# A change to a kernel

A Trainium2 kernel in Tile. Each change is traced through the code before it is run; then its result is given, and at the end why.

## The inputs

From the reference program:

~~~python
D_MODEL = 1024
BATCH = 1
SEQ = 512
DEPTH = 2
CHUNK = 64
N_EVEN = (DEPTH + 1) // 2
N_ODD = DEPTH // 2
D_FF = 2816
DEEPNORM_ALPHA = (2 * DEPTH) ** 0.25
DEEPNORM_BETA = (8 * DEPTH) ** -0.25
LN_EPS = 1e-5
NEG_INF = -1e30
ATT_HEAD_DIM = 64
ATT_WIDTH = 3 * D_MODEL // 4
ATT_HEADS = ATT_WIDTH // ATT_HEAD_DIM
N_PREV_CHUNKS = 8
N_BAND = N_PREV_CHUNKS + 1
REL_CLIP = 128
SSM_WIDTH = D_MODEL - ATT_WIDTH
SSM_GROUP = 16
SSM_GROUPS = SSM_WIDTH // SSM_GROUP
SSM_STATE = 64
DT_MIN = 1e-3
DT_MAX = 1e-1
POOL_WINDOWS = (2, 4, 8, 16)
POOL_WIDTH = D_MODEL // 2
POOL_GROUP = POOL_WIDTH // len(POOL_WINDOWS)
SGU_WIDTH = D_MODEL - POOL_WIDTH
SGU_CHUNK = 128
SGU_HEADS = 4
SGU_HEAD_DIM = SGU_WIDTH // SGU_HEADS
AB_IN = 3 * ATT_WIDTH + SSM_WIDTH
CD_IN = POOL_WIDTH + 2 * SGU_WIDTH
kernel_name = 'hybrid_chunk_causal_encoder'
_first_inputs = setup_inputs
_narrow_inputs = setup_inputs
~~~

The reference program's inputs, by name, type and shape:

~~~text
x: float32 [1, 512, 1024]
ln_g: float32 [2, 3, 1024]
ln_b: float32 [2, 3, 1024]
ffn_w_gate: float32 [2, 2, 1024, 2816]
ffn_w_up: float32 [2, 2, 1024, 2816]
ffn_w_down: float32 [2, 2, 2816, 1024]
ab_w_in: float32 [1, 1024, 2560]
ab_w_out: float32 [1, 1024, 1024]
att_rel_bias: float32 [1, 12, 257]
ssm_a_re: float32 [1, 16, 64]
ssm_a_im: float32 [1, 16, 64]
ssm_log_dt: float32 [1, 16]
ssm_b_re: float32 [1, 16, 64, 16]
ssm_b_im: float32 [1, 16, 64, 16]
ssm_c_re: float32 [1, 16, 16, 64]
ssm_c_im: float32 [1, 16, 16, 64]
ssm_d: float32 [1, 256]
ssm_w_glu: float32 [1, 256, 256]
ssm_b_glu: float32 [1, 256]
cd_w_in: float32 [1, 1024, 1536]
cd_w_out: float32 [1, 1024, 1024]
pool_w: float32 [1, 4, 128, 128]
pool_scale: float32 [1, 512]
sgu_ln_g: float32 [1, 512]
sgu_ln_b: float32 [1, 512]
sgu_w_s: float32 [1, 4, 128, 128]
sgu_b_s: float32 [1, 4, 128]
~~~

## The kernel

This version passes the check below. Parts that the changes do not touch are left out, as marked.

~~~python
import math
from contextlib import contextmanager
from functools import partial
import concourse.bass as bass
import concourse.tile as tile
from concourse import mybir
from concourse.masks import make_identity
from concourse._compat import with_exitstack
F32 = mybir.dt.float32
F32R = mybir.dt.float32r
I32 = mybir.dt.int32
AF = mybir.ActivationFunctionType
ALU = mybir.AluOpType
P = 128
SEQ = 512
D = 1024
NT = SEQ // P
NK = D // P
DFF = 2816
NF = DFF // P
HEADS = 12
NPAIR = HEADS // 2
AW = 768
G = 16
GH = 16
SCH = 8
NC = SEQ // SCH
ALPHA = float(4 ** 0.25)
EPS = 1e-5
RAW = 4
LATE = 3
NEG = -1e30
GELU_C = math.sqrt(2.0 / math.pi)
QSLOTS = 9
S5STEPS = (0, 4, 2, 1, 1, 1, 1)
NSLOTS = 14
MAGIC = 12582912.0
# ... lines 38 to 43 left out
class Trunk:
    def __init__(self, ctx, tc):
        self.tc = tc
        self.nc = tc.nc
        self.const = ctx.enter_context(tc.tile_pool(name="const", bufs=1))
        self.ident = self.const.tile([P, P], F32, name="ident")
        make_identity(self.nc, self.ident)
        self.cst = self.const.tile([P, 2], F32, name="cst")
        self.nc.gpsimd.memset(self.cst[:, 0:1], -0.5)
        self.nc.gpsimd.memset(self.cst[:, 1:2], -1.0 / D)
        self.xp = ctx.enter_context(tc.tile_pool(name="xp", bufs=1))
        self.xh = self.xp.tile([P, NK, SEQ], F32R, name="xh")
        self.xl = self.xp.tile([P, NK, SEQ], F32R, name="xl")
        self.w = ctx.enter_context(tc.tile_pool(name="w", bufs=5))
        self.sm = ctx.enter_context(tc.tile_pool(name="sm", bufs=4))
        self.ps = ctx.enter_context(tc.tile_pool(name="psum", bufs=8, space=bass.MemoryType.PSUM))
        self.pending = []
        self.got, self.coming = [], []
        self.dram = ctx.enter_context(tc.tile_pool(name="dram", bufs=1, space=bass.MemoryType.DRAM))
    @contextmanager
    def as_written(self, *engines):
        ins = self.nc.cur_bb.bb.instructions
        last = ins[-1]
        yield
        start = next(k for k in reversed(range(len(ins))) if ins[k] is last) + 1
        info = mybir.DependencyInfo(mybir.DependencyClass.NoSync, mybir.DependencyReason.DATA)
        for e in engines:
            todo = [i for i in ins[start:] if i.engine == e]
            for a, b in zip(todo, todo[1:]):
                self.tc.add_manual_dep(b, a.name, info, reason="as_written")
    def bank(self):
        return self.ps.tile([P, 512], F32, tag="ps", name="ps")
    def split(self, src, hi, lo, scale=1.0):
        nc = self.nc
        nc.scalar.activation(out=hi, in_=src, func=AF.Copy, scale=scale)
        if isinstance(scale, float) and scale == 1.0:
            nc.vector.tensor_tensor(out=lo, in0=src, in1=hi.bitcast(F32), op=ALU.subtract)
        else:
            nc.vector.scalar_tensor_tensor(out=lo, in0=src, scalar=scale, in1=hi.bitcast(F32),
                                           op0=ALU.mult, op1=ALU.subtract)
    def load(self, ap, shape):
        if self.got:
            return self.got.pop(0)
        return self.halves(self.fetch(ap, shape), shape)
    def fetch(self, ap, shape):
        raw = self.w.tile([P] + shape, F32, tag="raw", name="raw", bufs=RAW)
        self.nc.sync.dma_start(raw, ap)
        return raw
    def halves(self, raw, shape):
        hi = self.w.tile([P] + shape, F32R, tag="whi", name="whi")
        lo = self.w.tile([P] + shape, F32R, tag="wlo", name="wlo")
        self.split(raw, hi, lo)
        return hi, lo
    def load_next(self):
        if self.coming:
            self.got, got = [], self.got
            got.append(self.load(*self.coming.pop(0)))
            self.got = got
    def mm3(self, ps, ah, al, bh, bl, start, stop, onto=False):
        mm = partial(self.nc.tensor.matmul, skip_group_check=onto)
        mm(ps, ah, bh, start=start, stop=False)
        mm(ps, ah, bl, start=False, stop=False)
        mm(ps, al, bh, start=False, stop=stop)
    def to_xt(self, t, src):
        for h in range(2):
            p = self.bank()
            for j in range(4):
                k = 4 * h + j
                self.nc.tensor.transpose(p[:, j * P:(j + 1) * P], src[:, k * P:(k + 1) * P], self.ident)
            pv = p.rearrange("p (j c) -> p j c", j=4)
            self.split(pv, self.xh[:, 4 * h:4 * h + 4, t * P:(t + 1) * P],
                       self.xl[:, 4 * h:4 * h + 4, t * P:(t + 1) * P])
    def rstd(self, var, scale, eps):
        nc = self.nc
        v = self.sm.tile([P, 2], F32, name="rs")
        nc.gpsimd.tensor_scalar(out=v[:, 0:1], in0=var, scalar1=scale, scalar2=eps, op0=ALU.mult, op1=ALU.add)
        nc.gpsimd.tensor_tensor(out=v[:, 1:2], in0=v[:, 0:1], in1=self.cst[:, 0:1], op=ALU.pow)
        return v[:, 1:2]
    def ln_params(self, g_ap, b_ap):
        g = self.w.tile([P, D], F32, tag="raw", name="lng", bufs=RAW)
        b = self.w.tile([P, D], F32, tag="raw", name="lnb", bufs=RAW)
        self.nc.sync.dma_start(g, g_ap.partition_broadcast(P))
        self.nc.sync.dma_start(b, b_ap.partition_broadcast(P))
        return g, b
    def ln_tile(self, t, z, p0, p1, yscale, g, b, out=None, spill=None):
        s = self.sm.tile([P, 6], F32, name="st")
        for h, p in enumerate((p0, p1)):
            self.add_to(z[:, h * 512:(h + 1) * 512], p, yscale, s[:, h:h + 1])
        self.ln_rest(t, z, s, (p0, p1), g, b, out, spill)
    def add_to(self, zz, p, scale, total=None):
        self.nc.vector.scalar_tensor_tensor(out=zz, in0=p, scalar=scale, in1=zz, op0=ALU.mult, op1=ALU.add,
                                            **({} if total is None else {"accum_out": total}))
    def ln_rest(self, t, z, s, junk, g, b, out=None, spill=None):
        nc = self.nc
        nmu = s[:, 2:3]
        nc.vector.scalar_tensor_tensor(out=nmu, in0=s[:, 0:1], scalar=s[:, 1:2], in1=self.cst[:, 1:2],
                                       op0=ALU.add, op1=ALU.mult)
        for h, p in enumerate(junk):
            nc.scalar.activation(out=p, in_=z[:, h * 512:(h + 1) * 512], func=AF.Square, bias=nmu,
                                 accum_out=s[:, 3 + h:4 + h])
        n = self.w.tile([P, D], F32, tag="zf", name="zf", bufs=2)
        nc.vector.scalar_tensor_tensor(out=n, in0=z, scalar=nmu, in1=g, op0=ALU.add, op1=ALU.mult)
        nc.gpsimd.tensor_tensor(out=s[:, 5:6], in0=s[:, 3:4], in1=s[:, 4:5], op=ALU.add)
        rs = self.rstd(s[:, 5:6], 1.0 / D, EPS)
        if out is not None:
            for h in range(2):
                c = slice(h * 512, h * 512 + 512)
                nc.vector.scalar_tensor_tensor(out=n[:, c], in0=n[:, c], scalar=rs, in1=b[:, c], op0=ALU.mult, op1=ALU.add)
                nc.sync.dma_start(out[:, c], n[:, c])
            return
        nc.vector.scalar_tensor_tensor(out=n, in0=n, scalar=rs, in1=b, op0=ALU.mult, op1=ALU.add)
        def finish():
            self.to_xt(t, n)
            if spill is not None:
                nc.scalar.activation(out=n, in_=n, func=AF.Copy, scale=ALPHA)
                nc.sync.dma_start(spill[t], n)
            else:
                nc.scalar.activation(out=z, in_=n, func=AF.Copy, scale=ALPHA)
        self.pending.append(finish)
    def flush(self, keep=0):
        while len(self.pending) > keep:
            self.pending.pop(0)()
    def cols(self, bks, stat, a=0, b=SEQ):
        for k in range(NK):
            for bk, f in bks:
                hi, lo = stat(k, f)
                self.mm3(bk[:, a:b], hi, lo, self.xh[:, k, a:b], self.xl[:, k, a:b], k == 0, k == NK - 1)
    def load_x(self, x, xt):
        raw = []
        for t in range(NT):
            self.nc.sync.dma_start(xt[t], x[t * P:(t + 1) * P])
            if t < 2:
                raw.append(self.fetch(*self.coming[t]))
        with self.as_written(mybir.EngineType.Activation, mybir.EngineType.DVE):
            for t in range(2):
                self.to_xt(t, xt[t])
                self.got.append(self.halves(raw[t], self.coming[t][1]))
        for t in range(2, NT):
            self.pending.append(lambda t=t: self.to_xt(t, xt[t]))
    def ffn(self, xt, wg, wu, wd, g_ap, b_ap, out=None, spill=None, fetch=None, side=None, res=4):
        nc, tc = self.nc, self.tc
        with tc.tile_pool(name="act", bufs=1, reuse_waits="tile") as ap, \
                tc.tile_pool(name="at", bufs=2, reuse_waits="tile") as at:
            late = LATE if side is not None else 0
            early = NF - 2 * late
            act = [ap.tile([P, 2, SEQ], F32R, name=f"act{f}") for f in range(early)]
            steps = iter(())
            with self.as_written(*([mybir.EngineType.PE] if late else [])):
                for fg in range(NF // 2):
                    if fg == 1 and late:
                        steps = side([ap.tile([P, 2048], F32R if i == LATE - 1 else F32, tag=f"late{i}", name=f"side{i}")
# ... lines 195 to 198 left out
                    if 2 * fg >= early:
                        a = ap.tile([P, 2, 2, SEQ], F32R, tag=f"late{fg - early // 2}", name="actl")
# ... lines 201 to 217 left out
                    for f in range(2):
                        th = at.tile([P, SEQ], F32, name="th")
# ... lines 220 to 227 left out
            def down(F, t, hi, lo, hs=(0, 1)):
                for h in hs:
                    self.mm3(bk[t][h], act[F][:, 0, t * P:t * P + P], act[F][:, 1, t * P:t * P + P],
                             hi[:, h * 512:h * 512 + 512], lo[:, h * 512:h * 512 + 512],
                             F == 0, F == NF - 1)
            for F in range(NF - res):
                hi, lo = self.load(wd[F * P:F * P + P], [D])
                for t in range(NT):
                    down(F, t, hi, lo)
            kept = [self.load(wd[F * P:F * P + P], [D]) for F in range(NF - res, NF)]
            g, b = self.ln_params(g_ap, b_ap)
            for t in range(NT):
                for h in range(2):
                    for r in range(res):
                        down(NF - res + r, t, *kept[r], hs=(h,))
                    self.flush(1)
                if t >= NT - 2:
                    self.load_next()
                self.ln_tile(t, xt[t], bk[t][0], bk[t][1], 0.25, g, b,
                             None if out is None else out[t * P:(t + 1) * P], spill)
    def ffn7(self, xt, wg, wu, wd, g_ap, b_ap, out=None, fetch=None, groups=(4, 4), res=4):
        nc, tc = self.nc, self.tc
        tt = nc.vector.tensor_tensor
        wv = wd.rearrange("(j two p) d -> two p j d", two=2, p=P)
        b11, b12, b21, b22 = (wv[i][:, :, c:c + 512] for i in range(2) for c in (0, 512))
        first = [sum(groups[:i]) for i in range(len(groups) + 1)]
        n7 = first[-1]
        with tc.tile_pool(name="act", bufs=1, reuse_waits="tile") as ap, \
                tc.tile_pool(name="at", bufs=2, reuse_waits="tile") as at:
            slots = {}
            def slot():
                return ap.tile([P, 2, 7, 256], F32R, tag="sl", name="sl", bufs=max(groups))
            def up(fg):
                bk, jobs = {}, []
                for m, W in enumerate((wg, wu)):
                    Wv = W.rearrange("(k p) f -> p k f", p=P)
                    for f in range(2):
                        bk[m, f] = self.bank()
# ... lines 266 to 279 left out
                else:
                    hb = at.tile([P, 8, 256], F32, name="hb")
                for f in range(2):
                    th = at.tile([P, SEQ], F32, name="th")
# ... lines 284 to 300 left out
                self.split(hb[:, 0:7], sl[:, 0], sl[:, 1])
            def part(b, banks, js, w, start, stop, onto=False):
                hi, lo = w
                for i, j in enumerate(js):
                    for t in range(2):
                        c = slice(t * P, t * P + P)
                        self.mm3(banks[t], slots[j][:, 0, b, c], slots[j][:, 1, b, c], hi[:, i], lo[:, i],
                                 start and i == 0, stop and i == len(js) - 1, onto)
            def down(gi):
                js = list(range(first[gi], first[gi + 1]))
                units = [js[i:i + 2] for i in range(0, len(js), 2)]
                Y, Z, X, V = ([self.bank() for _ in range(2)] for _ in range(4))
                def take(banks, half, col, scale):
                    for t in range(2):
                        self.add_to(xt[2 * half + t][:, col * 512:col * 512 + 512], banks[t], scale)
                held = []
                for u in units:
                    shape, rows = [len(u), 512], slice(u[0], u[-1] + 1)
                    at_end = u is units[0], u is units[-1]
                    w11, w12 = (ap.tile([P] + shape, F32, tag=n, name=n, bufs=2) for n in ("b11", "b12"))
# ... lines 321 to 326 left out
                    t1 = self.w.tile([P] + shape, F32, tag="raw", name="raw", bufs=RAW)
# ... lines 328 to 360 left out
            def rest(F, t, hi, lo, hs=(0, 1)):
                for h in hs:
                    self.mm3(bk[t][h], slots[F][0][:, t * P:t * P + P], slots[F][1][:, t * P:t * P + P],
                             hi[:, h * 512:h * 512 + 512], lo[:, h * 512:h * 512 + 512],
                             F == 2 * n7, F == NF - 1)
# ... lines 366 to 372 left out
            for t in range(NT):
# ... lines 374 to 379 left out
                self.ln_tile(t, xt[t], bk[t][0], bk[t][1], 0.25, g, b,
                             None if out is None else out[t * P:(t + 1) * P])
    def out_proj(self, W, stat, order, get_z, g_ap, b_ap, spill=None):
        Wv = W.rearrange("(c p) d -> p c d", p=P)
        groups = [order[i:i + 2] for i in range(0, 8, 2)]
        res = {}
        ba = []
        def part(bk, t, c, h, hi, lo, i):
            sh, sl = stat[c]
            self.mm3(bk, sh[:, t * P:t * P + P], sl[:, t * P:t * P + P], hi, lo, i == 0, i == 7)
        def fetch(grp, h):
            raw = Wv[:, grp[0]:grp[1] + 1, h * 512:h * 512 + 512]
            return self.load(raw, [2, 512])
# ... lines 393 to 417 left out
    def gelu2(self, y, out, tmp):
        nc = self.nc
        nc.scalar.activation(out=tmp, in_=y, func=AF.Square)
        nc.vector.tensor_scalar(out=tmp, in0=tmp, scalar1=0.044715, scalar2=1.0, op0=ALU.mult, op1=ALU.add)
        nc.vector.tensor_tensor(out=tmp, in0=tmp, in1=y, op=ALU.mult)
        nc.scalar.activation(out=tmp, in_=tmp, func=AF.Tanh, scale=GELU_C)
        nc.vector.scalar_tensor_tensor(out=out, in0=tmp, scalar=1.0, in1=y, op0=ALU.add, op1=ALU.mult)
# ... lines 425 to 439 left out
    def s5_prepare(self, pk_ap, slots):
        nc = self.nc
        c = self.const
        self.mag8 = c.tile([P, G], F32, name="mag8")
        self.bg = c.tile([P, 2], F32, name="bglu")
        self.s5d = {n: self.dram.tile([P, G * P], F32, name="s5" + n) for n in ("bh", "bl", "ch", "cl", "th", "tl")}
        self.s5r = [self.dram.tile([P, G * NC], F32, name=f"s5r{i}") for i in range(2)]
        self.us_d = self.dram.tile([SEQ, G * GH], F32, name="us_d")
        tt, ts, stt = nc.vector.tensor_tensor, nc.vector.tensor_scalar, nc.vector.scalar_tensor_tensor
        free = [[t, 0] for t in slots[:-1]]
        def take(*shape):
            n = math.prod(shape)
            for f in free:
                if f[1] + n <= 2048:
                    v = f[0][:, f[1]:f[1] + n]
                    f[1] += n
                    names = "abc"[:len(shape)]
                    return v if len(shape) == 1 else v.rearrange(
                        f"p ({' '.join(names)}) -> p {' '.join(names)}", **dict(zip(names, shape)))
            raise ValueError("no room")
# ... lines 460 to 470 left out
        def unit(cn, sn):
            tt(out=t1, in0=cn, in1=cn, op=ALU.mult)
            tt(out=t2, in0=sn, in1=sn, op=ALU.mult)
            tt(out=t1, in0=t1, in1=t2, op=ALU.add)
            ts(out=t1, in0=t1, scalar1=-0.5, scalar2=1.5, op0=ALU.mult, op1=ALU.add)
            tt(out=cn, in0=cn, in1=t1, op=ALU.mult)
            tt(out=sn, in0=sn, in1=t1, op=ALU.mult)
# ... lines 478 to 492 left out
        def horner(out, coefs):
            ts(out=out, in0=x2, scalar1=coefs[0], scalar2=None, op0=ALU.mult)
            for cf in coefs[1:]:
                stt(out=out, in0=out, scalar=cf, in1=x2, op0=ALU.add, op1=ALU.mult)
# ... lines 497 to 506 left out
        PR = take(G, SCH + 1)
        PI = take(G, SCH + 1)
# ... lines 509 to 514 left out
        def double(R, I, lo, n, a, b):
            r0, i0 = R[:, :, lo:lo + n], I[:, :, lo:lo + n]
            k = lo + n - 1
            rn = R[:, :, k:k + 1].to_broadcast([P, R.shape[1], n])
            im = I[:, :, k:k + 1].to_broadcast([P, R.shape[1], n])
            a, b = a[:, :, 0:n], b[:, :, 0:n]
            tt(out=a, in0=r0, in1=rn, op=ALU.mult)
            tt(out=b, in0=i0, in1=im, op=ALU.mult)
            tt(out=R[:, :, lo + n:lo + 2 * n], in0=a, in1=b, op=ALU.subtract)
            tt(out=a, in0=r0, in1=im, op=ALU.mult)
            tt(out=b, in0=i0, in1=rn, op=ALU.mult)
            tt(out=I[:, :, lo + n:lo + 2 * n], in0=a, in1=b, op=ALU.add)
        for n in (1, 2, 4):
            double(PR, PI, 1, n, u, w)
        RR = take(G, SCH)
        RI = take(G, SCH)
# ... lines 531 to 551 left out
        V = take(G, GH)
        W = take(G, GH)
        X = take(G, GH)
# ... lines 555 to 573 left out
        for _ in range(3):
# ... lines 575 to 589 left out
        yield
        def keep(src, name, gc):
            i = nkeep[0] % 2
            nkeep[0] += 1
            h, l = (slots[-1][:, (2 * i + x) * 512:(2 * i + x + 1) * 512].rearrange("p (g n) -> p g n", g=4) for x in range(2))
            sh4 = [P, 4, P] if len(src.shape) == 3 else None
            hv, lv = (h, l) if sh4 else (x.rearrange("p g (t h) -> p g t h", h=GH) for x in (h, l))
            self.split(src, hv, lv)
            for x, nm in ((h, name + "h"), (l, name + "l")):
                nc.sync.dma_start(self.s5d[nm][:, gc * 512:(gc + 1) * 512],
                                  x.bitcast(F32).rearrange("p g n -> p (g n)"))
        for gc in range(4):
            gs = slice(4 * gc, 4 * gc + 4)
            def bc(x, y, n):
                return x[:, gs].unsqueeze(2).to_broadcast([P, 4, n, GH]), \
                    y[:, gs].unsqueeze(3).to_broadcast([P, 4, n, GH])
# ... lines 606 to 628 left out
    def mix_ab(self, W, Wout, rel, wglu, g_ap, b_ap, xspill, spill):
        nc, tc = self.nc, self.tc
        Wv = W.rearrange("(k p) f -> p k f", p=P)
        tt, ts, stt = nc.vector.tensor_tensor, nc.vector.tensor_scalar, nc.vector.scalar_tensor_tensor
        with tc.tile_pool(name="m1", bufs=1, reuse_waits="tile") as m1, \
                tc.tile_pool(name="m2", bufs=2, reuse_waits="tile") as m2:
            strips = []
            for i in range(2):
                s = m1.tile([P, 512], F32, name=f"strip{i}")
# ... lines 638 to 641 left out
            def ask(name, c0, n):
                weights[name] = [self.load(Wv[:, k:k + 1024 // n, c0:c0 + n], [1024 // n, n])
                                 for k in range(0, NK, 1024 // n)]
            def ask_qk(w, p):
                ask("qk"[w] + str(p), w * AW + p * P, P)
            def ask_v(r):
                ask(f"v{r}", 2 * AW + r * 256, 256)
            vt = {}
            def values(r, tiles):
                if 2 * r not in vt:
                    for p in (2 * r, 2 * r + 1):
                        vt[p] = m1.tile([P, NT, 4, 64], F32R, tag="vy", name=f"v{p}", bufs=6)
                for t in tiles:
                    bk = self.bank()
                    for k in range(NK):
                        hi, lo = weights[f"v{r}"][k // 4]
                        self.mm3(bk[:, 0:256], self.xh[:, k, t * P:t * P + P], self.xl[:, k, t * P:t * P + P],
                                 hi[:, k % 4], lo[:, k % 4], k == 0, k == NK - 1)
                        if k % 2 and k < NK - 1:
                            yield
                    for q in range(2):
                        src = bk[:, q * P:(q + 1) * P].rearrange("p (h d) -> p h d", h=2)
                        v = vt[r * 2 + q]
                        self.split(src, v[:, t, 0::3], v[:, t, 1:3])
                    yield
            def qk(p, out):
                for nm, sc in (("q", -0.125), ("k", 1.0)):
                    hi, lo = weights[nm + str(p)][0]
                    bk = self.bank()
                    for k in range(NK):
                        self.mm3(bk, hi[:, k], lo[:, k], self.xh[:, k], self.xl[:, k], k == 0, k == NK - 1)
                        if k < NK - 1:
                            yield
                    h = m2.tile([P, SEQ], F32R, tag=nm + "h", name=nm + "h")
                    l = m2.tile([P, SEQ], F32R, tag=nm + "l", name=nm + "l")
# ... lines 677 to 680 left out
            def strip(n):
                s = strips[n % 2]
                rp = m2.tile([P, 256], F32, tag="rp", name="rp", bufs=1)
                nc.sync.dma_start(rp, rel[:, n])
                ts(out=s[:, 256:448], in0=rp[:, 0:192], scalar1=rp[:, 0:1], scalar2=-1.0,
                   op0=ALU.subtract, op1=ALU.mult)
                ts(out=s[64:128, 448:512], in0=rp[64:128, 192:256], scalar1=rp[64:128, 0:1], scalar2=-1.0,
                   op0=ALU.subtract, op1=ALU.mult)
            def scores(p, q_h, q_l, k_h, k_l, pr):
                pr += [m2.tile([P, 1280], F32, tag="pr", name="pr") for _ in range(2)]
                sums = [self.sm.tile([P, 4], F32, name="sums") for _ in range(2)]
                mx = [self.sm.tile([P, 4], F32, name="mx") for _ in range(2)]
                for tiles in ((0, 1), (2,), (3,)):
                    banks = [self.bank() for _ in range(2)]
                    parts, o = [], 0
                    for i in tiles:
                        w = (i + 1) * P
                        parts.append((i, w, o))
                        for n, (a, b) in enumerate(((q_h, k_h), (q_l, k_h), (q_h, k_l))):
                            for h in range(2):
                                r = slice(64 * h, 64 * h + 64)
                                nc.tensor.matmul(banks[h][:, o:o + w], a[r, i * P:i * P + P], b[r, :w],
                                                 start=n == 0, stop=n == 2)
                        o += w
                    for h in range(2):
                        for i, w, o in parts:
                            bk = banks[h][:, o:o + w]
                            nc.vector.tensor_tensor_reduce(out=bk, in0=bk, in1=strips[h][:, 512 - w:512], scale=1.0,
                                                           scalar=3e38, op0=ALU.add, op1=ALU.min,
                                                           accum_out=mx[h][:, i:i + 1])
                        for i, w, o in parts:
                            nc.scalar.activation(out=pr[h][:, off[i]:off[i] + w], in_=banks[h][:, o:o + w], func=AF.Exp,
                                                 scale=-1.0, bias=mx[h][:, i:i + 1], accum_out=sums[h][:, i:i + 1])
                    yield
                    for h in range(2):
                        sm = sums[h][:, tiles[0]:tiles[-1] + 1]
                        nc.vector.reciprocal(out=sm, in_=sm)
                        for i in tiles:
                            pi = pr[h][:, off[i]:off[i] + (i + 1) * P]
                            nc.scalar.activation(out=pi, in_=pi, func=AF.Copy, scale=sums[h][:, i:i + 1])
                if p < NPAIR - 1:
                    for h in range(2):
                        strip(2 * p + 2 + h)
                for _ in range(NSLOTS - 11):
                    yield
            yf = [None]
            def weigh(n, pr):
                p, h = n // 2, n % 2
                if h == 0:
                    yf[0] = m1.tile([P, SEQ], F32, tag="yf", name="yf")
                tmp = m1.tile([P, SEQ], F32, tag="ytmp", name="ytmp")
                pv = self.bank()
                wait = []
                def product(parts, ph, pl):
                    for j, o, w in parts:
                        va = vt[p][:, j, 2 * h:2 * h + 2].rearrange("p a d -> p (a d)")
                        nc.tensor.matmul(pv[:, j * P:], va, ph[:, o:o + w], start=j == 0, stop=False)
                        nc.tensor.matmul(pv[:, j * P:], va, pl[:, o:o + w], start=False, stop=j == NT - 1)
                for parts in (((0, 0, 512),), ((1, 0, 384),), ((2, 0, 256), (3, 256, 128))):
                    if len(wait) == 2:
# ... lines 741 to 747 left out
                    ph = m2.tile([P, SEQ], F32R, tag="ph", name="ph")
                    pl = m2.tile([P, SEQ], F32R, tag="pl", name="pl")
# ... lines 750 to 758 left out
                if h == 1:
                    y = m1.tile([P, 2, SEQ], F32R, tag="vy", name=f"y{p}", bufs=6)
# ... lines 761 to 763 left out
            def s5_in(tiles):
                hl = weights["us"]
                for t in tiles:
                    bk = self.bank()
                    for k in range(NK):
                        hi, lo = hl[k // 4]
                        self.mm3(bk[:, 0:256], self.xh[:, k, t * P:t * P + P], self.xl[:, k, t * P:t * P + P],
                                 hi[:, k % 4], lo[:, k % 4], k == 0, k == NK - 1)
                    ut = m1.tile([P, 256], F32, tag="tg", name="ut", bufs=2)
                    nc.scalar.activation(out=ut, in_=bk[:, 0:256], func=AF.Copy)
                    nc.sync.dma_start(self.us_d[t * P:(t + 1) * P], ut)
            def s5_u(uh, ul):
                zt = self.w.tile([P, SCH, P], F32, tag="zf", name="zt", bufs=2)
                z = m1.tile([P, 8, SCH, GH], F32, tag="sz", name="sz")
# ... lines 778 to 792 left out
            def s5_s():
                sh = m1.tile([P, G, NC], F32R, tag="ssh", name="ssh")
                sl = m1.tile([P, G, NC], F32R, tag="ssl", name="ssl")
                for x in (sh, sl):
                    nc.gpsimd.memset(x.bitcast(F32)[:, :, 0:1], 0.0)
                return sh, sl
            def mats(name, gc, tags=None):
                out = []
                for i, x in enumerate("hl"):
                    if tags:
                        t = m1.tile([P, 4, P], F32R, tag=tags[i], name="st" + x)
                    else:
                        t = m2.tile([P, 4, P], F32R, tag="st" + x, name="st" + x)
                    nc.sync.dma_start(t.bitcast(F32).rearrange("p g n -> p (g n)"),
                                      self.s5d[name + x][:, gc * 512:(gc + 1) * 512])
                    out.append(t)
                return out
            def s5_state(j, uh, ul, sh, sl):
                gs = slice(8 * j, 8 * j + 8)
                rc = m1.tile([P, 512], F32, tag="rc", name="rc")
                rs = m1.tile([P, 512], F32, tag="rs", name="rs")
# ... lines 814 to 825 left out
                a, b, c = (m1.tile([P, 512], F32, tag="t" + x, name="t" + x) for x in "abc")
                yield
                top, bot = slice(0, 64), slice(64, 128)
                def rotate(src, out, tmp, op):
                    tt(out=out, in0=src, in1=rc, op=ALU.mult)
                    yield
                    tt(out=tmp[top], in0=src[bot], in1=rs[bot], op=ALU.mult)
                    yield
                    tt(out=tmp[bot], in0=src[top], in1=rs[top], op=ALU.mult)
                    yield
                    tt(out=out, in0=out, in1=tmp, op=op)
# ... lines 837 to 849 left out
            def ask_out(q, j):
                out_mats.append((mats("t", 2 * j + q), mats("c", 2 * j + q, (("ta", "tb"), ("rc", "rs"))[j])))
            def s5_out(q, uh, ul, sh, sl, z):
                y = m1.tile([P, 512], F32, tag="tg", name="y5", bufs=2)
                t = m1.tile([P, 512], F32, tag="tc", name="t5")
                for j in range(2):
                    (th, tl), (ch, cl) = out_mats.pop(0)
                    if q + j < 2:
                        ask_out(*((0, 1), (1, 0), (1, 1))[2 * q + j])
                    bk = self.bank()
                    for i in range(4):
                        g = 8 * j + 4 * q + i
                        o = bk[0:NC, i * P:(i + 1) * P]
                        self.mm3(o, uh[:, g], ul[:, g], th[:, i], tl[:, i], True, False)
                        self.mm3(o, sh[:, g], sl[:, g], ch[:, i], cl[:, i], False, True)
                        yield
                    nc.scalar.activation(out=y[j * NC:(j + 1) * NC], in_=bk[0:NC], func=AF.Copy)
                self.gelu2(y, y, t)
                zv = z[:, :, q * 64:(q + 1) * 64].rearrange("c t (g h) -> c g t h", h=GH)
                nc.scalar.activation(out=zv, in_=y.rearrange("c (g t h) -> c g t h", g=4, h=GH), func=AF.Copy)
                yield
            def s5_turn(z, gth, banks):
                for q in range(2):
                    bk = self.bank()
                    for t in range(4):
                        nc.tensor.transpose(bk[:, t * P:(t + 1) * P], z[:, 4 * q + t], self.ident)
                    src = bk.rearrange("p (t j c) -> p t j c", j=2, c=NC)
                    banks.append(src)
                    views = [x.rearrange("p j (c t) -> p t j c", t=SCH)[:, 4 * q:4 * q + 4] for x in gth]
                    self.split(src, *views)
                    yield
            def s5_glu(gh, gl, banks):
                hi, lo = weights["glu"]
                yh = m1.tile([P, 2, SEQ], F32R, tag="ssh", name="ybh")
                yl = m1.tile([P, 2, SEQ], F32R, tag="ssl", name="ybl")
                for j in range(2):
                    bk = self.bank()
                    for k in range(2):
                        self.mm3(bk, hi[:, k, j * P:(j + 1) * P], lo[:, k, j * P:(j + 1) * P], gh[:, k], gl[:, k],
                                 k == 0, k == 1)
                        if not k:
                            yield
                    th = m1.tile([P, 512], F32, tag="tg", name="th5", bufs=2)
                    nc.scalar.activation(out=th, in_=bk, func=AF.Tanh, scale=0.25, bias=self.bg[:, j:j + 1])
                    tv = th.rearrange("p (c t) -> p t c", t=SCH)
                    for q in range(2):
                        tq = tv[:, 4 * q:4 * q + 4]
                        stt(out=tq, in0=tq, scalar=1.0, in1=banks[q][:, :, j], op0=ALU.add, op1=ALU.mult)
                    self.split(th, yh[:, j], yl[:, j], 0.25)
                    stat[6 + j] = (yh[:, j], yl[:, j])
                    yield
            stat = [None] * 8
            def every(g):
                for _ in g:
                    pass
            ask_v(0)
            ask("us", 3 * AW, 256)
            every(values(0, (0, 1)))
            self.flush(1)
            s5_in((0, 1))
            self.flush()
            ask_qk(0, 0)
            s5_in((2, 3))
            ask_qk(1, 0)
            strip(0)
            strip(1)
            u = [m1.tile([P, G, NC], F32R, tag=t, name=t) for t in ("uh", "ul")]
            every(values(0, (2,)))
            cur = []
            su = s5_u(*u)
            next(su)
            ask_v(1)
            for i, _ in enumerate(qk(0, cur)):
                if i in (10, 12, 14):
                    next(su)
            every(values(0, (3,)))
            ask_qk(0, 1)
            def get_z(t):
                z = m2.tile([P, D], F32, tag="pr", name="z")
                nc.sync.dma_start(z, xspill[t])
                return z
            proj = self.out_proj(Wout, stat, [0, 1, 2, 3, 6, 7, 4, 5], get_z, g_ap, b_ap, spill)
            ss, ys, gth = [], [], []
            def others(p):
                if p == 0:
                    ss.extend(s5_s())
                    yield from s5_state(0, *u, *ss)
                    yield from values(1, (0, 1))
                if p == 1:
                    yield from s5_state(1, *u, *ss)
                    yield from values(1, (2, 3))
                    ask_out(0, 0)
                if p == 2:
                    ys.append(m1.tile([P, SCH, P], F32, tag="sz", name="sz"))
                    yield from s5_out(0, *u, *ss, ys[0])
                    yield from values(2, (0, 1))
                if p == 3:
                    yield from values(2, (2, 3))
                    yield from s5_out(1, *u, *ss, ys[0])
                if p == 4:
                    gth.extend(m1.tile([P, 2, SEQ], F32R, tag=t, name="g" + t) for t in ("uh", "ul"))
                    yield
                    banks = []
                    yield from s5_turn(ys[0], gth, banks)
                    yield
                    yield from s5_glu(*gth, banks)
                    next(proj)
                    yield
# ... lines 958 to 960 left out
            length = [23, 23, 17, 17, 9, 28]
            ahead = {(0, 1): (ask_qk, 1, 1)}
            for p in range(4):
                ahead[p, 6] = (ask_qk, 0, p + 2)
                ahead[p, 9] = (ask_qk, 1, p + 2)
            ahead[1, 11] = (ask_v, 2)
            def ask_glu():
                weights["glu"] = self.load(wglu.rearrange("(k p) f -> p k f", p=P), [2, 256])
            ahead[3, 10] = (ask_glu,)
            def pair(p, cur):
                pr = []
                yield from scores(p, *cur, pr)
                a, b = (weigh(2 * p + h, pr[h]) for h in range(2))
                for _ in range(3):
                    next(a)
                    yield
                for _ in range(2):
                    next(a)
                    next(b)
                    yield
                for _ in b:
                    yield
            with self.as_written(mybir.EngineType.PE):
                for p in range(NPAIR):
                    nxt = []
                    q = qk(p + 1, nxt) if p < NPAIR - 1 else iter(())
                    oth = others(p)
                    a, b, i = 0, 0, 0
                    for _ in pair(p, cur):
# ... lines 990 to 993 left out
                        while a < i * 16 / QSLOTS:
                            a += 1
                            next(q, None)
                        while b < i * length[p] / NSLOTS:
                            b += 1
                            next(oth, None)
# ... lines 1000 to 1003 left out
    def mix_cd(self, W, Wout, pool_w, pool_s, ln2, wsT, b_s, xt, g_ap, b_ap):
        nc, tc = self.nc, self.tc
        Wv = W.rearrange("(k p) f -> p k f", p=P)
        tt, ts, stt = nc.vector.tensor_tensor, nc.vector.tensor_scalar, nc.vector.scalar_tensor_tensor
        PAD = 16
        with tc.tile_pool(name="n1", bufs=1, reuse_waits="tile") as n1, \
                tc.tile_pool(name="n2", bufs=2, reuse_waits="tile") as n2:
            lgb = n1.tile([P, 2, 512], F32, name="lgb")
            nc.sync.dma_start(lgb, ln2.partition_broadcast(P))
            bsb = n1.tile([P, 4, P], F32, name="bsb")
            nc.sync.dma_start(bsb, b_s.partition_broadcast(P))
            psc = n1.tile([P, 4], F32, name="psc")
            nc.sync.dma_start(psc, pool_s)
            wsr = n1.tile([P, 4, P], F32, name="wsr")
            nc.sync.dma_start(wsr, wsT.rearrange("h s t -> s h t"))
            nc.gpsimd.affine_select(out=wsr, in_=wsr, pattern=[[0, 4], [1, P]], compare_op=ALU.is_ge, fill=0.0,
                                    base=0, channel_multiplier=-1)
            wsh = n1.tile([P, 4, P], F32R, name="wsh")
            wsl = n1.tile([P, 4, P], F32R, name="wsl")
            self.split(wsr, wsh, wsl)
            pwr = n1.tile([P, 4, P], F32, name="pwr")
            nc.sync.dma_start(pwr, pool_w.rearrange("g c d -> c g d"))
            pwh = n1.tile([P, 4, P], F32R, name="pwh")
            pwl = n1.tile([P, 4, P], F32R, name="pwl")
            self.split(pwr, pwh, pwl)
            inv = n1.tile([P, PAD], F32, name="inv")
            for i in range(PAD):
                nc.gpsimd.memset(inv[:, i:i + 1], 1.0 / (i + 1))
            pad = [n1.tile([P, PAD + SEQ], F32, name=f"pad{i}") for i in range(3)]
            for x in pad:
                nc.gpsimd.memset(x[:, 0:PAD], 0.0)
            wv = [self.load(Wv[:, kq * 2:kq * 2 + 2, 1024:1536], [2, 512]) for kq in range(4)]
            bks = [self.bank() for _ in range(NT)]
            for t in range(NT):
                if t >= 2:
                    self.flush(NT - 1 - t)
                for k in range(NK):
                    hi, lo = wv[k // 2]
                    self.mm3(bks[t], self.xh[:, k, t * P:t * P + P], self.xl[:, k, t * P:t * P + P],
                             hi[:, k % 2], lo[:, k % 2], k == 0, k == NK - 1)
            vh = [n1.tile([P, 512], F32R, name=f"vh{t}") for t in range(NT)]
            vl = [n1.tile([P, 512], F32R, name=f"vl{t}") for t in range(NT)]
            for t in range(NT):
                v = n2.tile([P, 512], F32, tag="v", name="v")
                tmp = n2.tile([P, 512], F32, tag="vt", name="vt")
                self.gelu2(bks[t], v, tmp)
                st = self.sm.tile([P, 6], F32, name="st1")
                mv = self.sm.tile([P, 2], F32, name="mv")
# ... lines 1052 to 1058 left out
            def cols(c0):
                hi, lo = self.load(Wv[:, :, c0:c0 + P], [NK, P])
                bk = self.bank()
                for k in range(NK):
                    self.mm3(bk, hi[:, k], lo[:, k], self.xh[:, k], self.xl[:, k], k == 0, k == NK - 1)
                return bk
            pooled, ug = {}, {}
            def pool_in(g, bk):
# ... lines 1067 to 1075 left out
                m = n2.tile([P, SEQ], F32, tag="pm", name="pm")
# ... lines 1077 to 1080 left out
                mh = n2.tile([P, SEQ], F32R, tag="mh", name="mh")
                ml = n2.tile([P, SEQ], F32R, tag="ml", name="ml")
                self.split(m, mh, ml)
                pooled[g] = (mh, ml)
            def result(i, src, scale):
                yh = n1.tile([P, SEQ], F32R, name=f"yh{i}")
                yl = n1.tile([P, SEQ], F32R, name=f"yl{i}")
                self.split(src, yh, yl, scale)
                stat.append((yh, yl))
            def pool_out(g):
                bk = self.bank()
                self.mm3(bk, pwh[:, g], pwl[:, g], *pooled[g], True, True)
                result(g, bk, psc[:, g:g + 1])
            def gate_in(h, bk):
                u = n2.tile([P, SEQ], F32, tag="v", name="u")
                tmp = n2.tile([P, SEQ], F32, tag="vt", name="vt")
                self.gelu2(bk, u, tmp)
                ug[h] = u
            def gate_out(h):
                sv = self.bank()
                for n in range(NT):
                    self.mm3(sv[:, n * P:(n + 1) * P], vh[n][:, h * P:(h + 1) * P], vl[n][:, h * P:(h + 1) * P],
                             wsh[:, h], wsl[:, h], True, True)
                svv = sv.rearrange("p (n t) -> p n t", n=NT)
                s = n2.tile([P, NT, P], F32, tag="pm", name="s")
                tt(out=s, in0=svv, in1=bsb[:, h].unsqueeze(1).to_broadcast([P, NT, P]), op=ALU.add)
                sf = s.rearrange("p n t -> p (n t)")
                tt(out=sf, in0=sf, in1=ug[h], op=ALU.mult)
                result(4 + h, sf, 0.5)
# ... lines 1110 to 1128 left out
def kernel_body(ctx, tc, x, ln_g, ln_b, wg, wu, wd, ab_in, ab_out, rel, s5pk, w_glu,
                      cd_in, cd_out, pool_w, pool_s, sgu_ln, wsT, b_s, out):
    k = Trunk(ctx, tc)
    s0 = [k.dram.tile([P, D], F32, name=f"s0_{t}") for t in range(NT)]
    s1 = [k.dram.tile([P, D], F32, name=f"s1_{t}") for t in range(NT)]
    def first(W, c0, n):
        Wv, w = W.rearrange("(k p) f -> p k f", p=P), 1024 // n
        k.coming = [(Wv[:, i * w:i * w + w, c0:c0 + n], [w, n]) for i in range(2)]
    with tc.tile_pool(name="xa", bufs=1, reuse_waits="tile") as xa:
        def x_tiles():
            pairs = [xa.tile([P, 2, D], F32, tag=f"x{i}", name=f"x{i}") for i in range(2)]
            return [pairs[t // 2][:, t % 2] for t in range(NT)]
        def x_again():
            xt = x_tiles()
            for t in range(NT):
                tc.nc.sync.dma_start(xt[t], x[t * P:(t + 1) * P])
                tc.nc.scalar.activation(out=xt[t], in_=xt[t], func=AF.Copy, scale=ALPHA)
            return xt
        def side(slots):
            return k.s5_prepare(s5pk, [xa.tile([P, 2048], F32, tag=f"x{i}", name=f"xs{i}") for i in range(2)] + slots)
# ... lines 1149 to 1154 left out
    with tc.tile_pool(name="xb", bufs=1, reuse_waits="tile") as xb:
        xt = [xb.tile([P, D], F32, name=f"xb{t}") for t in range(NT)]
        def x_back():
            for t in range(NT):
                tc.nc.sync.dma_start(xt[t], s1[t])
            return xt
# ... lines 1161 to 1167 left out
def _layout(i):
    import numpy as np
    idx = np.clip(128 + np.arange(P)[:, None] - np.arange(256)[None, :], -128, 128) + 128
    are, aim = (np.tile(i[n][0].T, (2, 1)) for n in ("ssm_a_re", "ssm_a_im"))
    ldt = np.tile(i["ssm_log_dt"][0][None, :], (P, 1))
    br, bi = (i[n][0].transpose(1, 0, 2).reshape(64, -1) for n in ("ssm_b_re", "ssm_b_im"))
    cr, ci = (i[n][0].transpose(2, 0, 1).reshape(64, -1) for n in ("ssm_c_re", "ssm_c_im"))
    dcol = np.tile(i["ssm_d"][0].reshape(G, GH).T, (SCH, 1))
# ... lines 1176 to 1189 left out
def kernel(**inputs):
# ... lines 1191 to 1197 left out
    for name, a in _layout({n: _np.asarray(v) for n, v in inputs.items()}).items():
        a = _np.ascontiguousarray(a)
        arrays[f"in_{name}_dram"] = a
        args.append(nc.dram_tensor(f"in_{name}_dram", a.shape, _mybir.dt.from_np(a.dtype), kind="ExternalInput").ap())
    args.append(nc.dram_tensor("out_0_dram", (SEQ, D), _mybir.dt.float32, kind="ExternalOutput").ap())
# ... lines 1203 to 1207 left out
~~~

## The check

Each version is built for the chip and then run in the instruction-level simulator with its race detector on. The run must end, and the outputs must be finite and agree with the reference within bounds. A version can fail by a data race, a semaphore race, a deadlock, NaN or inf, wrong values, a read of memory that it has not written, or a refusal by the build. The simulator fills memory that was never written with NaN and refuses most reads of bytes that still belong to an earlier tile. Tile gives a tile its slot at its first write; tiles of one tag take their slots in the order in which the code first writes them, while other ready work may be reordered; a deadlock over slots is found when the kernel is built.

## Change 1, to the kernel above

~~~diff
--- before.py
+++ after.py
@@ -125,15 +125,15 @@
         self.nc.sync.dma_start(g, g_ap.partition_broadcast(P))
         self.nc.sync.dma_start(b, b_ap.partition_broadcast(P))
         return g, b
-    def ln_tile(self, t, z, p0, p1, yscale, g, b, out=None, spill=None):
+    def ln_tile(self, t, z, p0, p1, yscale, g, b, out=None, spill=None, keep=False):
         s = self.sm.tile([P, 6], F32, name="st")
         for h, p in enumerate((p0, p1)):
             self.add_to(z[:, h * 512:(h + 1) * 512], p, yscale, s[:, h:h + 1])
-        self.ln_rest(t, z, s, (p0, p1), g, b, out, spill)
+        self.ln_rest(t, z, s, (p0, p1), g, b, out, spill, keep)
     def add_to(self, zz, p, scale, total=None):
         self.nc.vector.scalar_tensor_tensor(out=zz, in0=p, scalar=scale, in1=zz, op0=ALU.mult, op1=ALU.add,
                                             **({} if total is None else {"accum_out": total}))
-    def ln_rest(self, t, z, s, junk, g, b, out=None, spill=None):
+    def ln_rest(self, t, z, s, junk, g, b, out=None, spill=None, keep=False):
         nc = self.nc
         nmu = s[:, 2:3]
         nc.vector.scalar_tensor_tensor(out=nmu, in0=s[:, 0:1], scalar=s[:, 1:2], in1=self.cst[:, 1:2],
@@ -154,11 +154,10 @@
         nc.vector.scalar_tensor_tensor(out=n, in0=n, scalar=rs, in1=b, op0=ALU.mult, op1=ALU.add)
         def finish():
             self.to_xt(t, n)
+            to = n if spill is not None and not keep else z
+            nc.scalar.activation(out=to, in_=n, func=AF.Copy, scale=ALPHA)
             if spill is not None:
-                nc.scalar.activation(out=n, in_=n, func=AF.Copy, scale=ALPHA)
-                nc.sync.dma_start(spill[t], n)
-            else:
-                nc.scalar.activation(out=z, in_=n, func=AF.Copy, scale=ALPHA)
+                nc.sync.dma_start(spill[t], to)
         self.pending.append(finish)
     def flush(self, keep=0):
         while len(self.pending) > keep:
@@ -244,7 +243,7 @@
                 if t >= NT - 2:
                     self.load_next()
                 self.ln_tile(t, xt[t], bk[t][0], bk[t][1], 0.25, g, b,
-                             None if out is None else out[t * P:(t + 1) * P], spill)
+                             None if out is None else out[t * P:(t + 1) * P], spill, True)
     def ffn7(self, xt, wg, wu, wd, g_ap, b_ap, out=None, fetch=None, groups=(4, 4), res=4):
         nc, tc = self.nc, self.tc
         tt = nc.vector.tensor_tensor
@@ -678,10 +677,11 @@
                     out += [h, l]
                     yield
             off = [0, 128, 384, 768]
+            def ask_rp(p):
+                weights["rp"] = m1.tile([P, 2, 256], F32, tag="rp", name="rp")
+                nc.sync.dma_start(weights["rp"], rel[:, 2 * p:2 * p + 2])
             def strip(n):
-                s = strips[n % 2]
-                rp = m2.tile([P, 256], F32, tag="rp", name="rp", bufs=1)
-                nc.sync.dma_start(rp, rel[:, n])
+                s, rp = strips[n % 2], weights["rp"][:, n % 2]
                 ts(out=s[:, 256:448], in0=rp[:, 0:192], scalar1=rp[:, 0:1], scalar2=-1.0,
                    op0=ALU.subtract, op1=ALU.mult)
                 ts(out=s[64:128, 448:512], in0=rp[64:128, 192:256], scalar1=rp[64:128, 0:1], scalar2=-1.0,
@@ -721,6 +721,8 @@
                 if p < NPAIR - 1:
                     for h in range(2):
                         strip(2 * p + 2 + h)
+                    if p < NPAIR - 2:
+                        ask_rp(p + 2)
                 for _ in range(NSLOTS - 11):
                     yield
             yf = [None]
@@ -911,8 +913,10 @@
             ask_qk(0, 0)
             s5_in((2, 3))
             ask_qk(1, 0)
+            ask_rp(0)
             strip(0)
             strip(1)
+            ask_rp(1)
             u = [m1.tile([P, G, NC], F32R, tag=t, name=t) for t in ("uh", "ul")]
             every(values(0, (2,)))
             cur = []
@@ -942,13 +946,12 @@
                 if p == 2:
                     ys.append(m1.tile([P, SCH, P], F32, tag="sz", name="sz"))
                     yield from s5_out(0, *u, *ss, ys[0])
-                    yield from values(2, (0, 1))
+                    yield from s5_out(1, *u, *ss, ys[0])
+                    yield from values(2, (0,))
                 if p == 3:
-                    yield from values(2, (2, 3))
-                    yield from s5_out(1, *u, *ss, ys[0])
+                    yield from values(2, (1, 2, 3))
                 if p == 4:
                     gth.extend(m1.tile([P, 2, SEQ], F32R, tag=t, name="g" + t) for t in ("uh", "ul"))
-                    yield
                     banks = []
                     yield from s5_turn(ys[0], gth, banks)
                     yield
@@ -958,7 +961,7 @@
                 if p == 5:
                     for _ in zip(range(28), proj):
                         yield
-            length = [23, 23, 17, 17, 9, 28]
+            length = [23, 23, 22, 12, 10, 28]
             ahead = {(0, 1): (ask_qk, 1, 1)}
             for p in range(4):
                 ahead[p, 6] = (ask_qk, 0, p + 2)
@@ -1008,6 +1011,15 @@
         PAD = 16
         with tc.tile_pool(name="n1", bufs=1, reuse_waits="tile") as n1, \
                 tc.tile_pool(name="n2", bufs=2, reuse_waits="tile") as n2:
+            wv = [self.load(Wv[:, kq * 2:kq * 2 + 2, 1024:1536], [2, 512]) for kq in range(4)]
+            bks = [self.bank() for _ in range(NT)]
+            for t in range(NT):
+                if t >= 2:
+                    self.flush(NT - 1 - t)
+                for k in range(NK):
+                    hi, lo = wv[k // 2]
+                    self.mm3(bks[t], self.xh[:, k, t * P:t * P + P], self.xl[:, k, t * P:t * P + P],
+                             hi[:, k % 2], lo[:, k % 2], k == 0, k == NK - 1)
             lgb = n1.tile([P, 2, 512], F32, name="lgb")
             nc.sync.dma_start(lgb, ln2.partition_broadcast(P))
             bsb = n1.tile([P, 4, P], F32, name="bsb")
@@ -1032,15 +1044,6 @@
             pad = [n1.tile([P, PAD + SEQ], F32, name=f"pad{i}") for i in range(3)]
             for x in pad:
                 nc.gpsimd.memset(x[:, 0:PAD], 0.0)
-            wv = [self.load(Wv[:, kq * 2:kq * 2 + 2, 1024:1536], [2, 512]) for kq in range(4)]
-            bks = [self.bank() for _ in range(NT)]
-            for t in range(NT):
-                if t >= 2:
-                    self.flush(NT - 1 - t)
-                for k in range(NK):
-                    hi, lo = wv[k // 2]
-                    self.mm3(bks[t], self.xh[:, k, t * P:t * P + P], self.xl[:, k, t * P:t * P + P],
-                             hi[:, k % 2], lo[:, k % 2], k == 0, k == NK - 1)
             vh = [n1.tile([P, 512], F32R, name=f"vh{t}") for t in range(NT)]
             vl = [n1.tile([P, 512], F32R, name=f"vl{t}") for t in range(NT)]
             for t in range(NT):
~~~

### Trace

1. The diff, hunk by hunk.
 - `ln_tile` and `ln_rest` gain `keep`.
 - `finish` copies ALPHA·n into `z` when `keep` is set, and spills from `to`.
 - `ffn` passes `True`; `ffn7` does not.
 - `strip` reads half of a `[P, 2, 256]` tile that `ask_rp` fills. Tag `rp` moves from m2 (1024 B) to m1 (2048 B).
 - `scores` calls `ask_rp(p + 2)`, and the prologue calls `ask_rp(0)` and `ask_rp(1)`.
 - `others` runs `s5_out(1)` in pair 2, moves two V tiles to pair 3 and drops one `yield` in pair 4. `length` follows.
 - `mix_cd` moves the `wv` loads, four banks, the flushes and the matmuls ahead of the constants.

2. `rp` contents. `rel[:, 2 * p:2 * p + 2]` gives [P, 2, 256], and `weights["rp"][:, n % 2]` is [P, 256].
 - Prologue: `ask_rp(0)`, strips 0 and 1, `ask_rp(1)`.
 - Pair 0: strips 2 and 3 read rows 2 and 3, then `ask_rp(2)`.
 - Pair 3: strips 8 and 9 read the tile of `ask_rp(4)`, then `ask_rp(5)`.
 - Pair 4: strips 10 and 11 read rows 10 and 11; `4 < 4` is false, so nothing more is fetched. Pair 5 makes no strip.
 Every read has its own earlier write.

3. `rp` slot. One buffer serves the tag, so does a fetch wait for something behind it? `ask_rp(p + 2)` follows the two `strip` calls that read the old tile. Those depend only on the old DMA and on earlier reads of `strips[h]` in the score reductions. None needs the new DMA, so there is no cycle.

4. Space in `mix_ab`, in bytes per partition, from the printed tiles.
 - const 640, xp 32768.
 - w: raw 16384, whi 20480, wlo 20480, zf 8192, in all 65536.
 - sm: about 768.
 - m1: strips 4096, vy 24576, yf and ytmp 4096, tg 4096, sz 4096, ssh/ssl 8192, rc/rs/ta/tb/tc 10240, uh/ul 8192, rp 2048, in all 69632.
 - m2: q and k 16384, pr 10240, ph/pl 8192, sth/stl 8192, in all 43008.
 The sum is 212352. The Trainium skill puts the usable part at about 208 KiB, so about 500 bytes remain; the growth is 1024. The sum fits on printed lines.

5. That sum also bears on `xa`. Its two [P, 2, D] tiles take 16384 bytes, which cannot stand beside m1 and m2. Hence `xa` appears to be closed while `mix_ab` runs, which agrees with `get_z` reloading from `xspill`. The call lines are left out.

6. `others`, matrices. `ask_out(0, 0)` in pair 1 fills the first entry.
 - `s5_out(0)`, j=0 pops it and asks (0,1); j=1 asks (1,0).
 - `s5_out(1)`, j=0 has q+j=1, index 2, and asks (1,1); j=1 pops it and asks nothing.
 The order of pops matches the order of asks. States from both calls of `s5_state` are finished in pairs 0 and 1, and `ys[0]` exists.

7. Counts. `s5_out` yields 4+4+1=9, and a V tile yields 3+1=4. Pair 2 has 9+9+4=22, pair 3 has 12, both equal to `length`. Pair 4 has 2+1+4+1=8 against 10; surplus calls use `next(oth, None)`. The drain lines after the loop are left out, but the proportion of steps is the old one.

8. Tag `vy`, six slots: v0 to v3, y0, y1. Then v4, v5 and y2 follow in pair 2, and v4's first write is now near the pair's end, possibly after y2. If y2 comes first it takes v0's slot, v4 takes v1's and v5 takes v2's, whose last readers are pair 2's products, earlier in the PE order that `as_written` fixes. In the other order y2 waits for those same products. Neither closes a cycle. V tiles 1 to 3 arrive in pair 3, and pair 4 is their first reader.

9. `s5_turn` without its yield. The `gth` tiles take uh and ul, whose last readers `s5_out(1)` are two pairs back. This is safe.

10. `mix_cd`. The moved block uses `wv`, banks and `xh`, and none of the constants that now follow. It still holds the first `self.load` calls, so the prefetched `got` entries meet the same weights. Flushes of tiles 2 and 3 precede the matmuls that read them. `bks` remains defined before `gelu2(bks[t], ...)`.

11. `finish` in `ffn`. Values agree: ALPHA·n reaches `spill[t]` either way, and the DMA follows the copy through the tracked tile. At t=3, `flush(1)` leaves finish 2 pending, then finish 3 is appended. Two closures therefore leave `ffn`; `mix_ab` runs them at `self.flush(1)` and `self.flush()`. Formerly they touched only `n`, in pool `w`, which lives throughout. Now they execute `nc.scalar.activation(out=to, ...)` with `to = z = xt[t]`, a tile of `xa`, and then a DMA reads it.

12. By step 5 `xa` is closed by then, and its bytes go to tiles such as `strips` and `vt`, traced before the flush. Could the release wait for these late accessors? If releases depend on all accessors, m1's writers wait for the finishes. Those need banks: values 2, finish 2 two, `s5_in` 2, finish 3 two, exactly 8, so no bank cycle forms. If the pool's exit ends the tile's ownership, the spill DMA reads bytes that belong to an m1 tile. The printed lines do not decide which.

13. Weighing. The `rp`, scheduling and `mix_cd` parts close. The one live risk is the late write and read of `xt[2]` and `xt[3]`, the very access that the old spill branch avoided. The forecast leans slightly to a failure there, as an access to a tile whose bytes have passed to another; a pass remains possible if release follows the last accessor.

Verdict before the run: it reads memory that it has not written, or goes out of bounds (chance of passing: 46 in 100).

### Result

The version passed the check. It also gave the right result on a Trainium2 chip.

## Why change 1 passed

A near version read memory that it had not written, or went out of bounds:

~~~text
RuntimeError: Attempt to read data for sbuf tensor v4_4512 (id: 472) accessed memory that's potentially conflicting with
  - v1_3070 (line 652, id: 289)
~~~

From that version to this one:

~~~diff
--- before.py
+++ after.py
@@ -950,5 +950,6 @@
                     yield from values(2, (0,))
                 if p == 3:
-                    yield from values(2, (1,))
+                    yield from values(2, (1, 2, 3))
+                if p == 4:
                     gth.extend(m1.tile([P, 2, SEQ], F32R, tag=t, name="g" + t) for t in ("uh", "ul"))
                     banks = []
@@ -956,6 +957,4 @@
                     yield
                     yield from s5_glu(*gth, banks)
-                if p == 4:
-                    yield from values(2, (2, 3))
                     next(proj)
                     yield
@@ -963,5 +962,5 @@
                     for _ in zip(range(28), proj):
                         yield
-            length = [23, 23, 22, 11, 9, 28]
+            length = [23, 23, 22, 12, 10, 28]
             ahead = {(0, 1): (ask_qk, 1, 1)}
             for p in range(4):
@@ -971,5 +970,5 @@
             def ask_glu():
                 weights["glu"] = self.load(wglu.rearrange("(k p) f -> p k f", p=P), [2, 256])
-            ahead[2, 12] = (ask_glu,)
+            ahead[3, 10] = (ask_glu,)
             def pair(p, cur):
                 pr = []
~~~

The easiest place to break was the supply of V tiles to pair 4. Tag `vy` has six slots, so v4 takes a slot that an earlier tile used. `product` then reads `vt[p][:, j, 2 * h:2 * h + 2]` for j 0 to 3. `yield from values(2, (1, 2, 3))` stands under `p == 3`. With four yields per tile it makes 12, equal to that pair's `length`, so all splits into v4 are traced before pair 4 runs.

The near version put `yield from values(2, (2, 3))` under `p == 4`, paced over that same pair by a length of 9. Tile 3's split comes only at the eighth yield, while `weigh(8, ...)`, whose yields are left out, wants j 2 and 3 within the same pair. A read traced before its write has no dependency to wait on. The message agrees: a read of v4 finds bytes still belonging to v1. Which quarter and which matmul it was is likely, not named.

The rule comes from the checker, as the message shows it, and from Tile: the checker refuses most reads of bytes that still belong to an earlier tile, and Tile makes a read wait for a write of those bytes only if that write is traced earlier. The late `xt[t]` accesses also held: the Tile release depends on every accessor.

The trace in hindsight. Steps 12 and 13 went wrong: "If the pool's exit ends the tile's ownership, the spill DMA reads bytes that belong to an m1 tile." That was left open and then tipped the forecast. Tile generates a release per tile that depends on all of its accessors, and scheduling is done on leaving the TileContext, so accesses traced after a pool's `with` still count. The pool is also opened with `reuse_waits="tile"`. The run has no such fault, so the passing version does not carry the feared one.

Step 7 is false where it says "the proportion of steps is the old one": pair 4 had 9 yields for a length of 9 and now has 8 for 10. It is harmless through `next(oth, None)`.

Step 1 is false where it says that `others` "moves two V tiles to pair 3": pair 2 had tiles 0 and 1 and keeps tile 0, so only tile 1 moves, and tiles 2 and 3 were in pair 3 before.

Step 8 did state the real closure, "V tiles 1 to 3 arrive in pair 3, and pair 4 is their first reader", but step 13 did not rank it as the riskiest access. The byte sums of step 4 recount correctly.

To carry over. When work is moved between interleaved generators, check that every quarter of a tile is written in the trace before its first reader, counting yields against the pacing. A Tile access traced after its pool's `with` ends is not by itself a stale read, because the release depends on all accessors.
